# A change to a kernel

A Trainium2 kernel in raw Bass for eight cores. Each change is traced through the code before it is run; then its result is given, and at the end why.

## The inputs

From the reference program:

~~~python
D_MODEL = 2048
BATCH = 4
SEQ = 2048
DEPTH = 1
DEC_BATCH = 128
DEC_SEQ = 8
PAST_LEN = 16384
PAGE_SIZE = 128
N_META = 16
CONV_W = 3
D_CONV = D_MODEL // 2
GLA_HEADS = 4
GLA_DK = (D_MODEL // 2) // GLA_HEADS
GLA_DV = D_MODEL // GLA_HEADS
GATE_RANK = 16
GATE_TAU = 16.0
GLA_CHUNK = 16
D_FF = 5632
EPS = 1e-6
SPLIT_SIZES = (D_CONV, D_CONV, D_CONV,
               GLA_HEADS * GLA_DK, GLA_HEADS * GLA_DK,
               GLA_HEADS * GLA_DV, GLA_HEADS * GLA_DV,
               GATE_RANK, D_MODEL, D_MODEL)
IN_COLS = sum(SPLIT_SIZES)
SPLIT_POINTS = tuple(int(p) for p in np.cumsum(SPLIT_SIZES)[:-1])
kernel_name = "hybrid_conv_gla_convffn_step"
def setup_inputs(seed: int = 0) -> dict:
    key = jax.random.key(seed)
    ks = jax.random.split(key, 24)
    nrm = jax.random.normal
    f32 = jnp.float32
    return {
        "x_prompt": nrm(ks[0], (BATCH, SEQ, D_MODEL), f32),
        "x_sample": nrm(ks[1], (DEC_BATCH, DEC_SEQ, D_MODEL), f32),
        "state_conv": nrm(ks[2], (DEPTH, DEC_BATCH, CONV_W - 1, D_CONV), f32) * 0.5,
        "state_gla": nrm(ks[3], (DEPTH, DEC_BATCH, GLA_HEADS, GLA_DK, GLA_DV), f32) * 0.05,
        "state_ffn_conv": nrm(ks[4], (DEPTH, DEC_BATCH, CONV_W - 1, D_FF), f32),
        "meta_tokens": nrm(ks[5], (N_META, D_MODEL), f32),
        "norm_mix_g": 1.0 + 0.02 * nrm(ks[6], (DEPTH, D_MODEL), f32),
        "w_in": nrm(ks[7], (DEPTH, D_MODEL, IN_COLS), f32) * D_MODEL ** -0.5,
        "conv_mix_w": nrm(ks[8], (DEPTH, CONV_W, D_CONV), f32) * CONV_W ** -0.5,
        "w_conv_out": nrm(ks[9], (DEPTH, D_CONV, D_MODEL), f32) * D_CONV ** -0.5,
        "w_gate_up": nrm(ks[10], (DEPTH, GATE_RANK, GLA_HEADS * GLA_DK), f32) * GATE_RANK ** -0.5,
        "b_gate": 0.1 * nrm(ks[11], (DEPTH, GLA_HEADS * GLA_DK), f32),
        "gla_norm_g": 1.0 + 0.02 * nrm(ks[12], (DEPTH, GLA_DV), f32),
        "w_gla_out": nrm(ks[13], (DEPTH, GLA_HEADS * GLA_DV, D_MODEL), f32) * (GLA_HEADS * GLA_DV) ** -0.5,
        "w_o": nrm(ks[14], (DEPTH, D_MODEL, D_MODEL), f32) * D_MODEL ** -0.5,
        "norm_ffn_g": 1.0 + 0.02 * nrm(ks[15], (DEPTH, D_MODEL), f32),
        "w_ffn_up": nrm(ks[16], (DEPTH, D_MODEL, 2 * D_FF), f32) * D_MODEL ** -0.5,
        "ffn_conv_w": nrm(ks[17], (DEPTH, CONV_W, D_FF), f32) * CONV_W ** -0.5,
        "ffn_conv_b": 0.02 * nrm(ks[18], (DEPTH, D_FF), f32),
        "w_ffn_down": nrm(ks[19], (DEPTH, D_FF, D_MODEL), f32) * D_FF ** -0.5,
        "final_norm_g": 1.0 + 0.02 * nrm(ks[20], (D_MODEL,), f32),
    }
~~~

## The kernel

This version passes the check below. Parts that the changes do not touch are left out, as marked.

~~~python
import contextlib
import numpy as np
import concourse.bass as bass
import concourse.mybir as mybir
from concourse.bass_utils import run_bass_kernel_spmd
F32 = mybir.dt.float32
BF16 = mybir.dt.bfloat16
AF = mybir.ActivationFunctionType
ALU = mybir.AluOpType
AX = mybir.AxisListType
D = 2048
KC = 16
DFF = 5632
FC = 44
DCV = 1024
LEAD = 16
NPO = LEAD + 1024
NS = 128
T = NPO + NS
TP = 1024
EPS = 1e-6
H0 = 14
TH = T - H0
NT_ALL = [(0, 390), (390, 389), (779, 389)]
# ... lines 25 to 27 left out
NT_PRE = [(0, 512), (512, 512)]
CH_OWN = [(0, LEAD)] + [(LEAD + i * 128, 128) for i in range(8)]
CH_PRE = [(i * 128, 128) for i in range(8)]
SAMPLE = (NPO, NS)
TILES_OWN = CH_OWN + [SAMPLE]
OUT_TILES = [(LEAD + i * 128, 128) for i in range(9)]
NSLOT = 4
SLOT = 4096
NCOL = 34
FPARTS = [12, 12, 12, 8]
NAS = 14
SR_G, SR_V, SR_C, SR_A = 0.34, 0.34, 0.30, 0.30
O_CB, O_CC, O_CH, O_Q, O_K, O_V, O_G, O_ALR, O_GA, O_GB = 0, 1024, 2048, 3072, 4096, 5120, 7168, 9216, 9232, 11280
C_GMIX, C_GFFN, C_GGLA, C_CW, C_FW, C_FB = 0, 16, 32, 36, 60, 192
NCST = 236
NOSYNC_SAME = ("pe",)
class _Op:
    __slots__ = ("eng", "fn", "deps", "sig", "sigcnt", "lane", "lanecnt", "is_dma", "ph")
    def __init__(self, eng, fn, is_dma=False, lane=None):
        self.eng = eng
        self.fn = fn
        self.deps = []
        self.sig = False
        self.sigcnt = 0
        self.lane = lane
        self.lanecnt = 0
        self.is_dma = is_dma
class Prog:
    ENGS = ("pe", "act", "dve", "pool", "sp")
    COMPUTE = ("pe", "act", "dve", "pool")
    def __init__(self, nc):
        self.nc = nc
        self.ops = {e: [] for e in self.ENGS}
        self.last_w = {}
        self.readers = {}
        self.lane_cnt = {}
        self.lane_last = {}
        self.rng = {}
        self.over = {}
        self.phase = "init"
        self.scopes = False
    def reg(self, key, lo, hi):
        old = self.rng.get(key)
        if old == (lo, hi):
            return
        assert old is None, key
        self.rng[key] = (lo, hi)
        mine = []
        for k, (a, b) in self.rng.items():
            if k != key and a < hi and lo < b:
                mine.append(k)
                self.over[k].append(key)
        self.over[key] = mine
    def _track(self, o, reads, writes):
        o.ph = self.phase
        deps = {}
        def add(d):
            if d is not None and d is not o:
                deps[id(d)] = d
        for r in reads:
# ... lines 88 to 90 left out
        for w in writes:
# ... lines 92 to 94 left out
            for k in self.over.get(w, ()):
# ... lines 96 to 98 left out
                a, b = self.rng[k]
                if self.rng[w][0] <= a and b <= self.rng[w][1]:
                    self.last_w.pop(k, None)
                    self.readers.pop(k, None)
# ... lines 103 to 109 left out
    def op(self, eng, fn, reads=(), writes=()):
        o = _Op(eng, fn)
        self._track(o, reads, writes)
        self.ops[eng].append(o)
        return o
    def dma(self, eng, fn, lane, reads=(), writes=()):
        o = _Op(eng, fn, is_dma=True, lane=lane)
        self.lane_cnt[lane] = self.lane_cnt.get(lane, 0) + 1
        o.lanecnt = self.lane_cnt[lane]
        self.lane_last[lane] = o
        self._track(o, reads, writes)
        self.ops[eng].append(o)
        return o
    def barrier(self):
        lasts = []
        for e in self.ENGS:
            for o in reversed(self.ops[e]):
                if not o.is_dma and o.fn is not None:
                    lasts.append(o)
                    break
# ... lines 130 to 137 left out
    def emit(self):
        nc = self.nc
        for e in self.ENGS:
            for o in self.ops[e]:
                for d in o.deps:
                    if d.is_dma:
                        continue
                    if d.eng == o.eng and not o.is_dma and d.eng in NOSYNC_SAME:
                        continue
                    d.sig = True
# ... lines 148 to 154 left out
        with contextlib.ExitStack() as st:
            sem_e = {e: st.enter_context(nc.semaphore("s_" + e)) for e in self.COMPUTE}
            sem_l = {l: st.enter_context(nc.semaphore("l%d" % i)) for i, l in enumerate(lanes)}
            block = st.enter_context(nc.Block())
            handles = {"pe": block.tensor, "act": block.scalar, "dve": block.vector,
                       "pool": block.gpsimd, "sp": block.sync}
            def make(e):
                ops = self.ops[e]
                def body(eng):
                    known = {}
                    cur = [None, None]
                    for o in ops:
                        if self.scopes and o.ph != cur[0]:
                            if cur[0] is not None:
                                nc.leave_named_scope(cur[0], cur[1], False)
                            cur[0] = o.ph
                            cur[1] = nc.enter_named_scope(o.ph, False)[0]
                        need = {}
                        for d in o.deps:
                            if d.is_dma:
                                k, v = ("l", d.lane), 16 * d.lanecnt
                            else:
                                if d.eng == e and not o.is_dma and e in NOSYNC_SAME:
                                    continue
                                if not d.sig:
                                    continue
                                k, v = ("e", d.eng), d.sigcnt
# ... lines 182 to 191 left out
                        if o.is_dma:
                            ins.then_inc(sem_l[o.lane], 16)
                        elif o.sig:
                            ins.then_inc(sem_e[e], 1)
                    if e == "sp":
                        for l in lanes:
                            eng.wait_ge(sem_l[l], 16 * self.lane_cnt[l])
                    if self.scopes and cur[0] is not None:
                        nc.leave_named_scope(cur[0], cur[1], False)
                return body
            for e in self.ENGS:
                handles[e](make(e))
def fparts():
    out, c = [], 0
    for n in FPARTS:
        out.append((c, n))
        c += n
    return out
def ffn_order():
    parts = fparts()
    seq = []
    for p, (c0, n) in enumerate(parts):
        for q in range(n // 2):
            if p and q == 1:
                seq.append(("down", p - 1))
            seq.append(("up", p, c0 // 2 + q))
    seq.append(("down", len(parts) - 1))
    return seq
def weight_plan():
# ... lines 221 to 252 left out
def ring_slots(pl):
    out, pos = [], 0
    for (_, _, kcn, _, ncol) in pl:
        need = -(-kcn * ncol // SLOT)
        if pos % NSLOT + need > NSLOT:
            pos += NSLOT - pos % NSLOT
        out.append([(pos + q) % NSLOT for q in range(need)])
        pos += need
    return out
def plan_offsets(pl):
    offs, o = [], 0
    for (_, _, kcn, _, ncol) in pl:
        offs.append(o)
        o += 128 * kcn * ncol
    return offs, o
def build_nc(scopes=False):
# ... lines 269 to 271 left out
    def din(name, shape):
        return nc.dram_tensor(name, shape, F32, kind="ExternalInput").ap()
    def dout(name, shape):
        return nc.dram_tensor(name, shape, F32, kind="ExternalOutput").ap()
    xo = din("xo", [T, D])
    xp = din("xp", [TP, D])
    wflat = din("wflat", [nw])
    wg_d = din("wg", [16, 1024])
    bg_d = din("bg", [128, 8])
    walr_d = din("walr", [128, 256])
# ... lines 282 to 297 left out
    P = Prog(nc)
    P.scopes = scopes
    es = contextlib.ExitStack()
    def sb(name, shape, dt=F32):
        return es.enter_context(nc.sbuf_tensor("sb_sb_" + name, shape, dt))
    def mm(out, lhsT, rhs, start, stop, r, w):
        P.op("pe", lambda e: e.matmul(out, lhsT=lhsT, rhs=rhs, start=start, stop=stop), reads=r, writes=w)
    def tr(out, in_, ident, r, w):
        P.op("pe", lambda e: e.transpose(out, in_, ident), reads=r, writes=w)
    def act(out, in_, func, r, w, bias=None, scale=None, accum=None):
        kw = {}
        if bias is not None:
            kw["bias"] = bias
        if scale is not None:
            kw["scale"] = scale
        if accum is not None:
            kw["accum_out"] = accum
        P.op("act", lambda e: e.activation(out=out, in_=in_, func=func, **kw), reads=r, writes=w)
    def tt(out, in0, in1, op, r, w, eng="dve"):
        P.op(eng, lambda e: e.tensor_tensor(out=out, in0=in0, in1=in1, op=op), reads=r, writes=w)
    def ts(out, in0, s1, op0, r, w, s2=None, op1=None, eng="dve"):
        if op1 is None:
            P.op(eng, lambda e: e.tensor_scalar(out=out, in0=in0, scalar1=s1, scalar2=None, op0=op0), reads=r, writes=w)
        else:
            P.op(eng, lambda e: e.tensor_scalar(out=out, in0=in0, scalar1=s1, scalar2=s2, op0=op0, op1=op1),
                 reads=r, writes=w)
    def stt(out, in0, scalar, in1, op0, op1, r, w):
        P.op("dve", lambda e: e.scalar_tensor_tensor(out=out, in0=in0, scalar=scalar, in1=in1, op0=op0, op1=op1),
             reads=r, writes=w)
    def cp(out, in_, r, w, eng="dve"):
        P.op(eng, lambda e: e.tensor_copy(out=out, in_=in_), reads=r, writes=w)
    def memset(ap, val, w, eng="pool"):
        P.op(eng, lambda e: e.memset(ap, val), writes=w)
    ulane = {"n": 0}
    def dma(out, in_, lane, r=(), w=(), eng="sp"):
        if lane is None:
            ulane["n"] += 1
            lane = ("u", ulane["n"])
        P.dma(eng, lambda e: e.dma_start(out=out, in_=in_), lane=lane, reads=r, writes=w)
    ps = es.enter_context(nc.psum_tensor("ps", [128, 8, 512], F32))
# ... lines 338 to 351 left out
    PSB = lambda b: ("ps", b)
    arena_start = (nc.sbuf_base + 63) // 64 * 64
    ARF = nc.sbuf_top - arena_start - 128
    es.enter_context(nc.sbuf_tensor("sb_fence", [128, ARF // 4], F32))
    AR = (ARF - NSLOT * SLOT * 2) // 64 * 64
# ... lines 357 to 360 left out
    def AT(name, shape, dt, off, key=None, keys=None):
        nbytes = int(np.prod(shape[1:])) * (4 if dt == F32 else 2)
        assert off % 32 == 0 and off + nbytes <= AR, (name, off, nbytes, AR)
        cnt["n"] += 1
        if key is not None:
            P.reg(key, off, off + nbytes)
        if keys is not None:
            step = nbytes // len(keys)
            for i_, k_ in enumerate(keys):
                P.reg(k_, off + i_ * step, off + (i_ + 1) * step)
        return nc.alloc_sbuf_tensor_at("a%d_%s" % (cnt["n"], name), shape, dt, offset=arena_start + off)
    class Bump:
        def __init__(self, off, limit=None):
            self.off = off
            self.limit = limit
        def __call__(self, name, shape, dt=F32, key=None, keys=None):
            nbytes = int(np.prod(shape[1:])) * (4 if dt == F32 else 2)
            o = (self.off + 63) // 64 * 64
            self.off = o + nbytes
            if self.limit is not None:
                assert self.off <= self.limit, (name, self.off, self.limit)
            return AT(name, shape, dt, o, key, keys)
    BIGB = 16 * T * 2
    R0, R1, R2 = 0, BIGB, 2 * BIGB
    HB = 4 * TH * 2
    O_MT = [R1 + (HB * (h_ + 1) + 31) // 32 * 32 for h_ in range(4)]
    O_AB = (O_MT[3] + 8192 + 63) // 64 * 64
    SMPB = 31616
    O_SMP = (AR - SMPB) // 64 * 64
# ... lines 390 to 393 left out
    NTK = ["nT"] + [("nT", i_) for i_ in range(10)]
# ... lines 395 to 397 left out
    A = tA("Ao", [128, 2, T], F32, keys=[("A", 0), ("A", 1)])
    B = tA("Bo", [128, 2, T], F32, keys=[("B", 0), ("B", 1)])
    W6 = tA("W6", [96, 1024], BF16, key="W6")
    O_A6 = (tA.off + 63) // 64 * 64
    A6 = tA("A6", [96, T], BF16)
    wg = tA("wg", [16, 1024], F32, key="wg")
    O_VS = tA.off - 4096
    rm = tA("rmo", [128, T], BF16, key="rm")
    O_LATE = tA.off
    tL = Bump(O_LATE, O_SMP)
    KE = tL("KE", [128, 2, T], BF16, keys=[("KE", 0), ("KE", 1)])
    QE = tL("QE", [128, 2, T], BF16, key="QEall")
    U = tL("U", [128, 2, 512], F32, keys=[("U", 0), ("U", 1)])
# ... lines 411 to 417 left out
    QX = [tS("QX%d" % i, [128, 2, 248], BF16, key=("QX", i)) for i in range(2)]
    KX = [tS("KX%d" % i, [128, 128], BF16, key=("KX", i)) for i in range(2)]
# ... lines 420 to 431 left out
    O_KDT = O_LATE + 8 * D * 2
    KDt = AT("KDt", [128, 8, 1024], BF16, O_KDT, keys=[("KDt", 0), ("KDt", 1)])
    O_X0 = O_KDT + 16384
    O_PU = O_AB + D * 4
# ... lines 436 to 442 left out
    alrp = AT("alrp", [16, TP], F32, R0, keys=[("alrp", 0), ("alrp", 1)])
    wsp = [AT("wsp%d" % i, [16, 1024], BF16, O_X0 + D * 4 + 2048 * i, key=("wsp", i)) for i in range(2)]
    alr = AT("alro", [16, T], F32, O_PU, key="alr")
    osp = [AT("osp%d" % i, [16, T], BF16, O_PU + 4 * T + 2 * T * i) for i in range(2)]
# ... lines 447 to 450 left out
    assert 8 * T <= 4 * T * 4 - D * 4
    def split3(v, kv, hi, khi, lo, klo, c0, c1):
        act(hi[0:16, c0:c1], v[0:16, c0:c1], AF.Copy, [kv], [khi])
        tt(v[0:16, c0:c1], v[0:16, c0:c1], hi[0:16, c0:c1], ALU.subtract, [kv, khi], [kv])
        cp(lo[0][0:16, c0:c1], v[0:16, c0:c1], [kv], [klo[0]])
        tt(v[0:16, c0:c1], v[0:16, c0:c1], lo[0][0:16, c0:c1], ALU.subtract, [kv, klo[0]], [kv])
        cp(lo[1][0:16, c0:c1], v[0:16, c0:c1], [kv], [klo[1]])
    def spread(dst, kd, lo, klo, order, c0, c1):
        for i_, q_ in enumerate(order):
            s_, k_ = (dst, kd) if q_ == 0 else (lo[q_ - 1], klo[q_ - 1])
            dma(dst[16 * (i_ + 1):16 * (i_ + 2), c0:c1], s_[0:16, c0:c1], None, r=[k_], w=[(kd, i_)])
    W6K = ["W6"] + [("W6", i_) for i_ in range(5)]
    def A6K(i):
        return [("A6", i)] + [(("A6", i), i_) for i_ in range(5)]
    def nTk(i):
        t0, tn = NT_ALL[i]
        return ["nT"] + [("nT", k_) for k_, (a_, n_) in enumerate(TILES_OWN) if a_ < t0 + tn and t0 < a_ + n_]
    xbo = [O_X0, O_AB, O_KDT, O_KDT + 8192, R1]
    xb = [AT("xb%d" % i, [128, D], F32, o, key=("xb", i)) for i, o in enumerate(xbo)]
# ... lines 470 to 473 left out
    def load_x(i):
        if i < len(xsrc):
            src, t0, n = xsrc[i]
            dma(xb[xbuf[i]][0:n, :], src[t0:t0 + n, :], ("x", i), w=[("xb", xbuf[i])])
# ... lines 478 to 480 left out
    load_x(1)
    dma(wg[0:16, :], wg_d[0:16, :], None, w=["wg"])
    dma(bg[:], bg_d, None, w=["bg"])
    for i_ in range(2, 5):
# ... lines 485 to 489 left out
    cp(identb[:], identf[:], ["identf"], ["identb"])
    memset(ones[:], 1.0, ["ones"], eng="dve")
    rslots = ring_slots(pl)
    wstate = {"next_dma": 0, "next_use": 0, "released": 0}
# ... lines 494 to 501 left out
            holder[q] = i
        src = wflat[offs[i]:offs[i] + 128 * n].rearrange("(p n) -> p n", p=128)
        for c0 in range(0, n, 2048):
            c1 = min(n, c0 + 2048)
            dma(ring[:, s * SLOT + c0:s * SLOT + c1], src[:, c0:c1], ("w", s), r=[("xb", 2 + i)] if i < 2 else [],
                w=[("ring", s + c0 // SLOT)], eng="pool")
    def prefetch():
        wstate["released"] = wstate["next_use"]
        while wstate["next_dma"] < len(pl):
            if any(holder.get(q, -1) >= wstate["released"] for q in rslots[wstate["next_dma"]]):
                break
            issue_block_dma()
    def view_block(i):
        (_, _, kcn, _, ncol) = pl[i]
        s = rslots[i][0]
        v = ring[:, s * SLOT:s * SLOT + kcn * ncol].rearrange("p (k n) -> p k n", k=kcn)
        return v, [("ring", q) for q in rslots[i]]
    def next_block():
        i = wstate["next_use"]
        if wstate["next_dma"] <= i:
            prefetch()
        wstate["next_use"] += 1
        assert wstate["next_dma"] > i
        return view_block(i)
    prefetch()
    rot3 = {"b": 0}
    def dbank():
        rot3["b"] = (rot3["b"] + 1) % 3
        return rot3["b"]
    BP, BO, BT, BS = (3, 4), 5, 6, 7
    def grp(bank, M, N, lhs, rhs, kcn, reads):
        for kc in range(kcn):
            mm(ps[0:M, bank, 0:N], lhs(kc), rhs(kc), kc == 0, kc == kcn - 1, reads, [PSB(bank)])
    def grp4(bank, M, N, lhs, rhs, reads):
        for kc in range(KC):
            j = kc % 4
            mm(ps[32 * j:32 * j + M, bank, 0:N], lhs(kc), rhs(kc), kc < 4, kc >= KC - 4, reads, [PSB(bank)])
    def sum4(bank, M, N, tmp, ktmp, out, kout):
        cp(tmp, ps[0:M, bank, 0:N], [PSB(bank)], ktmp)
        for j in range(1, 4):
            o_, k_ = (out, kout) if j == 3 else (tmp, ktmp)
            tt(o_, tmp, ps[32 * j:32 * j + M, bank, 0:N], ALU.add, ktmp + [PSB(bank)], k_)
    def cgrp(blk, rk, j, src, skeys, t0, tn, kcn=16):
        bank = dbank()
        grp(bank, 128, tn, lambda kc: blk[:, kc, j * 128:(j + 1) * 128], lambda kc: src[:, kc, t0:t0 + tn],
            kcn, rk + skeys)
        return bank
    def norm1(i, xn, kn):
        src, t0, n = xsrc[i]
        kx, x = ("xb", xbuf[i]), xb[xbuf[i]]
        act(xn[0:n], x[0:n, :], AF.Square, [kx], [kn, ("st1", i)], accum=st1[0:n, i, 0:1])
        act(st1[0:n, i, 1:2], st1[0:n, i, 0:1], AF.Ln, [("st1", i)], [("st1a", i)], scale=1.0 / D, bias=EPS)
        act(st1[0:n, i, 2:3], st1[0:n, i, 1:2], AF.Exp, [("st1a", i)], [("st1b", i)], scale=-0.5)
        ts(xn[0:n], x[0:n, :], st1[0:n, i, 2:3], ALU.mult, [kx, ("st1b", i)], [kn])
    def norm2h(xn, kn, n, dst, dkeys, half):
        bank = 6 + half
        for k8 in range(8):
            kc = half * 8 + k8
            tr(psb[:, bank, k8 * 128:k8 * 128 + n], xn[0:n, kc * 128:(kc + 1) * 128],
               identb[0:n, 0:n], [kn, "identb"], [PSB(bank)])
        gview = cst[:, C_GMIX + half * 8:C_GMIX + half * 8 + 8].unsqueeze(2).to_broadcast([128, 8, n])
        pview = psb[:, bank, 0:1024].rearrange("p (k t) -> p k t", k=8)[:, :, 0:n]
        tt(dst(half), pview, gview, ALU.mult, [PSB(bank), "cst"], dkeys)
    def pre1(i):
        norm1(i, xnp[:, i, :], ("xnp", i))
        load_x({0: 5, 1: 6, 4: 7, 5: 8, 6: 9}.get(i, 99))
    def pre2(i, half):
        hf, q = i // 4, i % 4
        norm2h(xnp[:, i, :], ("xnp", i), 128,
               lambda half: npT[:, hf, half * 8:half * 8 + 8, q * 128:(q + 1) * 128], [("npT", hf)], half)
    def own1(i):
        norm1(8 + i, xno[i % 2][:, :], ("xno", i % 2))
        load_x(8 + i + 2)
    def own2(i, half):
        t0, n = TILES_OWN[i]
        norm2h(xno[i % 2][:, :], ("xno", i % 2), n,
               lambda half: nT[:, half * 8:half * 8 + 8, t0:t0 + n], [("nT", i)], half)
    def alr_pre(hf):
        bank = dbank()
        grp4(bank, 16, 512, lambda kc: alrw[:, kc, :], lambda kc: npT[:, hf, kc, :], ["alrw", ("npT", hf)])
        al_ = alrp[0:16, hf * 512:(hf + 1) * 512]
        sum4(bank, 16, 512, al_, [("alrp", hf)], al_, [("alrp", hf)])
    units = [(hf, h, dk) for hf in range(2) for h in range(4) for dk in range(2)]
    def logit_pre(u):
        hf, h, dk = units[u]
        b, c = u % 3, 2 * h + dk
        a, bb = Apre[b], Bpre[b]
        lb = (3, 5)[u % 2]
        mm(ps[:, lb, :], wg[0:16, c * 128:(c + 1) * 128], alrp[0:16, hf * 512:(hf + 1) * 512], True, True,
           ["wg", ("alrp", hf)], [PSB(lb)])
        if hf == 0:
            memset(a[:, 0:1], 0.0, [("Ap", b)], eng="dve")
        else:
            cp(a[:, 0:1], carry[:, c:c + 1], [("carry", c)], [("Ap", b)])
        act(a[:, 1:513], ps[:, lb, :], AF.Exp, [PSB(lb), "bg"], [("Ap", b)], scale=-1.0, bias=bg[:, c:c + 1])
        act(a[:, 1:513], a[:, 1:513], AF.Ln, [("Ap", b)], [("Ap", b)], bias=1.0)
        P.op("dve", lambda e: e.tensor_tensor_scan(
            out=bb[:, 0:513], data0=ones[:], data1=a[:, 0:513], initial=0.0, op0=ALU.mult, op1=ALU.add),
            reads=[("Ap", b), "ones"], writes=[("Bp", b)])
        if hf == 0:
            cp(carry[:, c:c + 1], bb[:, 512:513], [("Bp", b)], [("carry", c)])
    def decay_pre(u):
        b = u % 3
        a, bb = Apre[b], Bpre[b]
        act(a[:, 0:512], bb[:, 0:512], AF.Exp, [("Bp", b)], [("Ap", b)], scale=-1.0 / 16)
    def kd_tr(u):
        hf, h, dk = units[u]
        b, c = u % 2, 2 * h + dk
        for q in range(4):
            tr(psb[:, 4, q * 128:(q + 1) * 128], KDp[b][:, q * 128:(q + 1) * 128], identb[:, :],
               [("KDp", b), "identb"], [PSB(4)])
        act(KDt[:, hf * 4:hf * 4 + 4, c * 128:(c + 1) * 128], psb[:, 4, 0:512].rearrange("p (q k) -> p q k", q=4),
            AF.Copy, [PSB(4)], [("KDt", hf)])
    pre1(0)
    for i_ in range(4):
        pre2(i_, 0)
        if i_ < 3:
            pre1(i_ + 1)
        pre2(i_, 1)
    ts(bg[:], bg[:], -1.0, ALU.mult, ["bg"], ["bg"])
    alr_pre(0)
    logit_pre(0)
    logit_pre(1)
    decay_pre(0)
    aux = {0: [lambda: pre1(4), lambda: pre1(5), lambda: pre2(4, 0)], 1: [lambda: pre2(4, 1)],
           2: [lambda: pre1(6), lambda: pre2(5, 0)], 3: [lambda: pre2(5, 1), lambda: pre1(7)],
           4: [lambda: pre2(6, 0)], 5: [lambda: pre2(6, 1), lambda: pre2(7, 0)],
           6: [lambda: pre2(7, 1)], 13: [lambda: own1(0)], 15: [lambda: own1(1)]}
    for u, (hf, h, dk) in enumerate(units):
        if u == 7:
            alr_pre(1)
        if u + 2 < len(units):
            if u not in (6, 7):
                logit_pre(u + 2)
            if u == 7:
                logit_pre(8)
                logit_pre(9)
        kblk, kk = view_block(h)
        bank = dbank()
        grp(bank, 128, 512, lambda kc: kblk[:, kc, dk * 128:(dk + 1) * 128], lambda kc: npT[:, hf, kc, :], 16,
            kk + [("npT", hf)])
        if u + 1 < len(units):
            decay_pre(u + 1)
        if u > 0:
            kd_tr(u - 1)
        tt(KDp[u % 2][:, :], ps[:, bank, :], Apre[u % 3][:, 0:512], ALU.mult, [PSB(bank), ("Ap", u % 3)], [("KDp", u % 2)])
        if hf == 1 and dk == 1:
            wstate["next_use"] = h + 1
            prefetch()
        for f_ in aux.get(u, []):
            f_()
    kd_tr(len(units) - 1)
    P.phase = "P2"
    def rm_init():
        memset(rm[:], 1.0, ["rm"], eng="dve")
        memset(rm[:, 0:1], 0.0, ["rm"], eng="dve")
        memset(rm[:, LEAD:NPO:128], 0.0, ["rm"], eng="dve")
        memset(rm[:, NPO:T:8], 0.0, ["rm"], eng="dve")
    def gate_steps(h):
        out = []
        def lg(dk, i):
            def f():
                t0, tn = NT_ALL[i]
                bank = dbank()
                c = 2 * h + dk
                mm(ps[:, bank, 0:tn], W6[0:96, c * 128:(c + 1) * 128], A6[0:96, t0:t0 + tn], True, True,
                   W6K + A6K(i), [PSB(bank)])
                act(A[:, dk, t0:t0 + tn], ps[:, bank, 0:tn], AF.Exp, [PSB(bank), "bg"], [("A", dk)],
                    scale=-1.0, bias=bg[:, c:c + 1])
            return f
        def s1(dk):
            def f():
                act(A[:, dk, :], A[:, dk, :], AF.Ln, [("A", dk)], [("A", dk)], bias=1.0)
                P.op("dve", lambda e: e.tensor_tensor_scan(
                    out=B[:, dk, :], data0=rm[:], data1=A[:, dk, :], initial=0.0, op0=ALU.mult, op1=ALU.add),
                    reads=[("A", dk), "rm"], writes=[("B", dk)])
            return f
        def s2(dk):
            def f():
                act(A[:, dk, :], B[:, dk, :], AF.Exp, [("B", dk)], [("A", dk)], scale=1.0 / 16)
                act(B[:, dk, :], B[:, dk, :], AF.Exp, [("B", dk)], [("B", dk)], scale=-1.0 / 16)
                cp(dl[h % 2][:, dk, 0:1], B[:, dk, LEAD - 1:LEAD], [("B", dk)], [("dl", h % 2)])
                cp(dl[h % 2][:, dk, 1:9], B[:, dk, LEAD + 127:NPO:128], [("B", dk)], [("dl", h % 2)])
                cp(dls[h % 3][:, dk, :], B[:, dk, NPO + 7:T:8], [("B", dk)], [("dls", h % 3)])
            return f
        for dk in range(2):
            out += [lg(dk, 0), lg(dk, 1)]
        for dk in range(2):
            out += [lg(dk, 2), s1(dk)]
        out += [s2(0), s2(1)]
        return out
    def alr_own(i):
        t0, tn = NT_ALL[i]
        bank = dbank()
        grp4(bank, 16, tn, lambda kc: alrw[:, kc, :], lambda kc: nT[:, kc, t0:t0 + tn], ["alrw"] + nTk(i))
        al_ = alr[0:16, t0:t0 + tn]
        sum4(bank, 16, tn, al_, ["alr"], al_, ["alr"])
        split3(alr, "alr", A6, ("A6", i), osp, [("osp", 0, i), ("osp", 1, i)], t0, t0 + tn)
        spread(A6, ("A6", i), osp, [("osp", 0, i), ("osp", 1, i)], [1, 2, 0, 1, 0], t0, t0 + tn)
    msteps = []
    for i_ in range(10):
        msteps.append([lambda i=i_: own2(i, 0)])
        msteps.append([lambda i=i_: own2(i, 1)] + ([lambda i=i_: own1(i + 2)] if i_ + 2 < 10 else []))
    base_ = len(msteps)
    msteps[8].append(rm_init)
    for i_, k_ in ((2, 10), (1, 7), (0, 4)):
        msteps.insert(base_ - 20 + 2 * k_, [lambda i=i_: alr_own(i)])
    def w_split():
        split3(wg, "wg", W6, "W6", wsp, [("wsp", 0), ("wsp", 1)], 0, 1024)
        spread(W6, "W6", wsp, [("wsp", 0), ("wsp", 1)], [0, 0, 1, 1, 2], 0, 1024)
    msteps[base_ - 11].append(w_split)
    msteps += [[f_] for f_ in gate_steps(0)]
    for _r in range(2):
        for f_ in msteps.pop(0):
            f_()
    for m in range(32):
        dc, kh = m // 2, m % 2
        bank = dbank()
        grp(bank, 128, 512, lambda tl: xnp[:, tl, dc * 128:(dc + 1) * 128], lambda tl: KDt[:, tl, kh * 512:(kh + 1) * 512],
            8, [("xnp", t_) for t_ in range(8)] + [("KDt", 0), ("KDt", 1)])
        for q in range(2):
            h = 2 * kh + q
            gm = cst[:, C_GMIX + dc:C_GMIX + dc + 1]
            if kh == 0:
                act(Mt[h][:, dc, :], ps[:, bank, q * 256:(q + 1) * 256], AF.Copy, [PSB(bank), "cst"], [("Mt", h)], scale=gm)
            else:
                ts(Mt[h][:, dc, :], ps[:, bank, q * 256:(q + 1) * 256], gm, ALU.mult, [PSB(bank), "cst"], [("Mt", h)])
        for _r in range(2 if len(msteps) > 32 - m else 1):
            if msteps:
                for f_ in msteps.pop(0):
                    f_()
    while msteps:
        for f_ in msteps.pop(0):
            f_()
    P.phase = "P3"
    dma(gnb[:], gnb_d, None, w=["gnb"])
    sv_ = seqmt[:, :].rearrange("p (g j r) -> p g j r", g=2, j=2)
    tt(seqpt[:, :].rearrange("p (g r) -> p g r", g=2), sv_[:, :, 0, :], sv_[:, :, 1, :], ALU.add, ["seqmt"], ["seqpt"])
    for i_ in range(2):
        memset(QX[i_][:], 0.0, [("QX", i_)], eng="dve")
    def ep_a(n, obank, b):
        act(ogs[b][0:n, :], ps[0:n, obank, :], AF.Square, [PSB(obank)], [("og", b), ("ost", b)], accum=ost[0:n, b, 0:1])
        act(ost[0:n, b, 1:2], ost[0:n, b, 0:1], AF.Ln, [("ost", b)], [("ost1", b)], scale=1.0 / 512, bias=EPS)
        act(ost[0:n, b, 2:3], ost[0:n, b, 1:2], AF.Exp, [("ost1", b)], [("ost2", b)], scale=-0.5)
    def ep_og(n, obank, b):
        stt(ogs[b][0:n, :], ps[0:n, obank, :], ost[0:n, b, 2:3], gnb[0:n, :], ALU.mult, ALU.mult,
            [PSB(obank), ("ost2", b), "gnb"], [("og", b)])
    def ep_b(h, t0, n, b):
        for c in range(4):
            tr(psb[:, BT, c * 128:c * 128 + n], ogs[b][0:n, c * 128:(c + 1) * 128], identb[0:n, 0:n],
               [("og", b), "identb"], [PSB(BT)])
        f = max(0, H0 - t0)
        pview = psb[:, BT, 0:512].rearrange("p (c t) -> p c t", c=4)[:, :, f:n]
        ov = ogT[:, 4 * h:4 * h + 4, t0 + f - H0:t0 + n - H0]
        tt(ov, pview, ov, ALU.mult, [PSB(BT), ("ogT", h)], [("ogT", h)])
    smp = {"n": 0, "ready": 0, "loaded": 0, "ep": None}
    def smp_ep(force=False):
        if smp["ep"] is None:
            return
        h, k = smp["ep"]
        if k > 0 and not force:
            smp["ep"] = (h, k - 1)
            return
        ep_b(h, NPO, 128, 1)
        smp["ep"] = None
    def smp_pair(n):
        i = n % 16
        p_, dk = i // 2, i % 2
        g, r = p_ // 4, p_ % 4
        return n // 16, i, p_, dk, 2 * g, r, [8 * g + r, 8 * g + 4 + r]
    def smp_load(n):
        if n < 64 and n == smp["loaded"]:
            h, i, p_, dk, q0, r, ss = smp_pair(n)
            dma(S0[n % 3][:, :, :], sgla[ss[0]:ss[1] + 1:4, h, dk].rearrange("j p n -> p j n"), ("s0", n % 3),
                w=[("S0", n % 3)])
            smp["loaded"] = n + 1
    def smp_prep(n):
        h, i, p_, dk, q0, r, ss = smp_pair(n)
        st, b = h % 3, n % 2
        cp(QX[b][:, :, 120:128],
           QEs[st][:, dk, :].rearrange("p (q t) -> p q t", q=4)[:, q0:q0 + 2, 8 * r:8 * r + 8],
           [("QEs", st)], [("QX", b)])
        ts(KX[b][:, :], kTs[st][:, dk * 128:(dk + 1) * 128], seqpt[:, p_:p_ + 1], ALU.mult,
           [("kTs", st), "seqpt"], [("KX", b)])
        act(S0b[b][:, :, :], S0[n % 3][:, :, :], AF.Copy, [("S0", n % 3)], [("S0b", b)])
    def smp_step():
        n = smp["n"]
        if n >= 64 or smp["ready"] <= n // 16:
            return False
        h, s, p_, dk, q0, r, ss = smp_pair(n)
        st, b = h % 3, n % 2
        if s == 0:
            smp_load(n)
            smp_load(n + 1)
            smp_prep(n)
        for j in range(2):
            t0 = 32 * (q0 + j)
            mm(ps[:, BP[j], :], KX[b][t0:t0 + 32, :], vts[st][t0:t0 + 32, :], True, True,
               [("KX", b), ("vts", st)], [PSB(BP[j])])
        for j in range(2):
            t0 = 32 * (q0 + j)
            mm(ps[t0:t0 + 32, BS, :], QX[b][:, j, 120 - 8 * r:152 - 8 * r], S0b[b][:, j, :], r == 0 and dk == 0, False,
               [("QX", b), ("S0b", b)], [PSB(BS)])
        if s == 15:
            mm(ps[:, BS, :], atts[st][:, :], vts[st][:, :], False, True, [("atts", st), ("vts", st)], [PSB(BS)])
        if s < 15:
            smp_prep(n + 1)
        for j in range(2):
            stt(S0[n % 3][:, j, :], S0[n % 3][:, j, :], dls[st][:, dk, ss[j]:ss[j] + 1], ps[:, BP[j], :],
                ALU.mult, ALU.add, [("S0", n % 3), ("dls", st), PSB(BP[j])], [("S0", n % 3)])
        dma(o_glas[ss[0]:ss[1] + 1:4, h, dk].rearrange("j p n -> p j n"), S0[n % 3][:, :, :], ("so", n % 3),
            r=[("S0", n % 3)])
        smp_load(n + 2)
        if s == 15:
            ep_a(128, BS, 1)
            ep_og(128, BS, 1)
            smp["ep"] = (h, 3)
        smp["n"] = n + 1
        return True
    acc = {"v": 0.0}
    def smp_tick(rate):
        smp_ep()
        acc["v"] += rate
        while acc["v"] >= 1.0:
            acc["v"] -= 1.0
            smp_step()
    def qkeys(t0, n):
        return [("QE", i) for i, (a_, b_) in enumerate(NT_ALL) if a_ < t0 + n and t0 < a_ + b_] + ["QEall"]
    def chain_step(h, ci):
        nch = len(CH_OWN)
        if ci < nch:
            t0, n = CH_OWN[ci]
            for dk in range(2):
                mm(ps[:, BP[dk], :], kT[0:n, ci, dk * 128:(dk + 1) * 128], vt[0:n, ci, :], True, True,
                   [("kT", ci), ("vt", ci)], [PSB(BP[dk])])
            if ci >= 1:
                ep_b(h, CH_OWN[ci - 1][0], CH_OWN[ci - 1][1], 0)
            mm(ps[0:n, BO, :], attma[0:n, ci, 0:n], vt[0:n, ci, :], True, False, [("attm", ci), ("vt", ci)], [PSB(BO)])
            for dk in range(2):
                mm(ps[0:n, BO, :], QE[:, dk, t0:t0 + n], Sbf[:, dk, :], False, dk == 1,
                   qkeys(t0, n) + [("Sbf", dk)], [PSB(BO)])
            for dk in range(2):
                sc = 1.0 if ci == 0 else dl[h % 2][:, dk, ci - 1:ci]
                stt(U[:, dk, :], U[:, dk, :], sc, ps[:, BP[dk], :], ALU.mult, ALU.add,
# ... lines 846 to 852 left out
            if ci == nch - 1:
                dma(o_glap[h].rearrange("d p n -> p d n"), U[:, :, :], "gp", r=[("U", 0), ("U", 1)])
        elif ci == nch:
            ep_b(h, CH_OWN[ci - 1][0], CH_OWN[ci - 1][1], 0)
    NCHS = len(CH_OWN) + 1
    def prep_steps(h):
        st = h % 3
        def trs(tiles):
            def f():
                for q, ti in enumerate(tiles):
                    t0, n = CH_OWN[ti]
                    for dk in range(2):
                        tr(psb[0:n, BT, q * 256 + dk * 128:q * 256 + (dk + 1) * 128], KE[:, dk, t0:t0 + n], identb[:, :],
                           [("KE", dk), "identb"], [PSB(BT)])
                n = CH_OWN[tiles[0]][1]
                act(kT[0:n, tiles[0]:tiles[-1] + 1, :],
                    psb[0:n, BT, 0:256 * len(tiles)].rearrange("p (q k) -> p q k", q=len(tiles)),
                    AF.Copy, [PSB(BT)], [("kT", t_) for t_ in tiles])
            return f
        def sc(tiles):
            def f():
                for q, ti in enumerate(tiles):
                    t0, n = CH_OWN[ti]
                    for dk in range(2):
                        mm(ps[0:n, BT, q * 128:q * 128 + n], KE[:, dk, t0:t0 + n], QE[:, dk, t0:t0 + n], dk == 0, dk == 1,
                           [("KE", dk)] + qkeys(t0, n), [PSB(BT)])
                n = CH_OWN[tiles[0]][1]
                m_ = len(tiles)
                tt(attma[0:n, tiles[0]:tiles[-1] + 1, 0:n],
                   ps[0:n, BT, :].rearrange("p (q t) -> p q t", q=4)[:, 0:m_, 0:n],
                   maskp[0:n, 0:n].unsqueeze(1).to_broadcast([n, m_, n]), ALU.mult,
                   [PSB(BT), "maskp"], [("attm", t_) for t_ in tiles])
            return f
        def smp_kd():
            cp(QEs[st][:, :, :], QE[:, :, NPO:T], qkeys(NPO, NS), [("QEs", st)])
            for dk in range(2):
                tt(kds[:, dk, :].rearrange("p (s t) -> p s t", s=16),
                   KE[:, dk, NPO:T].rearrange("p (s t) -> p s t", s=16),
                   dls[st][:, dk, :].unsqueeze(2).to_broadcast([128, 16, 8]), ALU.mult,
                   [("KE", dk), ("dls", st)], ["kds"])
        def smp_tr():
            for dk in range(2):
                tr(psb[:, BT, dk * 128:(dk + 1) * 128], kds[:, dk, :], identb[:, :], ["kds", "identb"], [PSB(BT)])
            act(kTs[st][:, :], psb[:, BT, 0:256], AF.Copy, [PSB(BT)], [("kTs", st)])
        def smp_sc():
            for dk in range(2):
                mm(ps[:, BT, 0:128], KE[:, dk, NPO:T], QE[:, dk, NPO:T], dk == 0, dk == 1,
                   [("KE", dk)] + qkeys(NPO, NS), [PSB(BT)])
            tt(atts[st][:, :], ps[:, BT, 0:128], masks[:, :], ALU.mult, [PSB(BT), "masks"], [("atts", st)])
        return [smp_kd, trs([1, 2, 3, 4]), sc([1, 2, 3, 4]), trs([5, 6, 7, 8]), sc([5, 6, 7, 8]), trs([0]), sc([0]),
                smp_tr, smp_sc]
    def G_groups(h):
        def f(blk, rk, j, c, i):
            t0, tn = NT14[i]
            bank = cgrp(blk, rk, j, nT, NTK, t0, tn)
            act(ogT[:, 4 * h + c, t0 - H0:t0 - H0 + tn], ps[:, bank, 0:tn], AF.Silu, [PSB(bank)], [("ogT", h)])
        for g2 in range(2):
            blk, rk = next_block()
            for j in range(2):
                for i in range(3):
                    f(blk, rk, j, 2 * g2 + j, i)
                    yield
            prefetch()
    def K_groups(h):
        blk, rk = next_block()
        for dk in range(2):
            for i, (t0, tn) in enumerate(NT_ALL):
                bank = cgrp(blk, rk, dk, nT, NTK, t0, tn)
                tt(KE[:, dk, t0:t0 + tn], ps[:, bank, 0:tn], A[:, dk, t0:t0 + tn], ALU.mult,
                   [PSB(bank), ("A", dk)], [("KE", dk)])
                yield
        prefetch()
    def Q_groups(h):
        blk, rk = next_block()
        for i, (t0, tn) in enumerate(NT_ALL):
            for dk in range(2):
                bank = cgrp(blk, rk, dk, nT, NTK, t0, tn)
                stt(QE[:, dk, t0:t0 + tn], ps[:, bank, 0:tn], 1.0 / 16, B[:, dk, t0:t0 + tn], ALU.mult, ALU.mult,
                    [PSB(bank), ("B", dk)], [("QE", i)])
                yield
        prefetch()
# ... lines 934 to 957 left out
    for h in range(4):
# ... lines 959 to 963 left out
        for gen in (K_groups(h), Q_groups(h)):
            for _ in gen:
                if h > 0 and ci < NCHS:
                    chain_step(h - 1, ci)
                    ci += 1
# ... lines 969 to 971 left out
        if h < 3:
            gs_ = gate_steps(h + 1)
            mix = []
            while todo or gs_:
                if gs_:
                    mix.append(gs_.pop(0))
# ... lines 978 to 981 left out
        for _ in V_groups(h):
            for _r in range(2 if len(todo) > 11 - k_ else 1):
                if todo:
                    todo.pop(0)()
# ... lines 986 to 997 left out
    LU = NPO - H0
# ... lines 999 to 1005 left out
    MB = 16 * TH * 2
    O5 = R2 + MB
    O_CB = (O5 + 4 * TH * 2 + 4 * 64 + 63) // 64 * 64
    cbuc = AT("cbuc", [128, 8, TH], BF16, O_CB, keys=[("cbuc", c) for c in range(8)])
    CBK = [("cbuc", c) for c in range(8)]
    assert O_CB + 8 * TH * 2 <= O_SMP, (O_CB, O_SMP)
    dma(stl[:, :], sconv, None, w=["stl"])
    def conv3(dst, src, LP, wcol, key_src, key_dst):
        regs = [(src[:, 0:LP + 2], dst[:, 0:LP], LP, None),
                (src[:, LP + 2:LP + 162].rearrange("p (s t) -> p s t", s=16),
                 dst[:, LP:LP + NS].rearrange("p (s t) -> p s t", s=16), 8, 16)]
        for (sv, dv, L, ns) in regs:
            def sl(k):
                return sv[:, k:k + L] if ns is None else sv[:, :, k:k + L]
            ts(dv, sl(0), cst[:, wcol:wcol + 1], ALU.mult, [key_src, "cst"], [key_dst])
            stt(dv, sl(1), cst[:, wcol + 1:wcol + 2], dv, ALU.mult, ALU.add, [key_src, "cst", key_dst], [key_dst])
            stt(dv, sl(2), cst[:, wcol + 2:wcol + 3], dv, ALU.mult, ALU.add, [key_src, "cst", key_dst], [key_dst])
    tick4 = {"ci": 0}
    def tick(r):
        if tick4["ci"] < NCHS:
            chain_step(3, tick4["ci"])
            tick4["ci"] += 1
        else:
            smp_tick(r)
    for c2 in range(4):
# ... lines 1031 to 1043 left out
        for j in range(2):
# ... lines 1045 to 1047 left out
            for i, (t0, tn) in enumerate(NT12):
                bank = cgrp(blk, rk, j, nT, NTK, t0, tn)
                pn = min(tn, NPO - t0)
                tt(ue[j][:, t0 - 12:t0 - 12 + pn], ps[:, bank, 0:pn], ccs[j][:, t0 - 12:t0 - 12 + pn], ALU.mult,
                   [PSB(bank), ("ccs", j)], [("ue", j)])
                if pn < tn:
                    tt(ues[:, :, 2:10], ps[:, bank, pn:tn].rearrange("p (s t) -> p s t", s=16),
                       ccs[j][:, NPO - 12:T - 12].rearrange("p (s t) -> p s t", s=16), ALU.mult,
                       [PSB(bank), ("ccs", j)], [("ue", j)])
                tick(SR_C)
# ... lines 1058 to 1071 left out
    NTH = [(t0 - H0, tn) for (t0, tn) in NT14]
    for c in range(8):
        bank = dbank()
# ... lines 1075 to 1081 left out
    O_CT = (t5.off + 63) // 64 * 64
# ... lines 1083 to 1105 left out
    ZSZ = D * 4
    ZOFF = [R1, R1 + ZSZ, 55872, 55872 + ZSZ]
    O_Z4 = (O_CT + 4 * TH + 63) // 64 * 64
    ZOFF += [O_Z4 + ZSZ * i for i in range(5)]
    O_XN = O_Z4 + 5 * ZSZ
    z = [AT("z%d" % i, [128, D], F32, o, key=("z", i)) for i, o in enumerate(ZOFF)]
    def load_z(i):
        t0, n = OUT_TILES[i]
        dma(z[i][:, :], xo[t0:t0 + n, :], ("z", i), w=[("z", i)])
# ... lines 1115 to 1139 left out
    for i in range(4):
        load_z(i)
    dma(xh[:, :], xo[H0:LEAD, :], None, w=["xh"])
    TILES6 = [(2, xh, "xh", 0)] + [(128, z[i], ("z", i), 2 + 128 * i) for i in range(9)]
    rot = {"b": 0}
    def bank_of(nb):
        b = rot["b"] % nb
        rot["b"] += 1
        return b
    def norm6_a(k):
        n, zt, kz, i0 = TILES6[k]
        b = k % 2
        kst = ("st6", k)
        P.op("dve", lambda e: e.tensor_reduce(out=st6[0:n, k, 4:5], in_=st6[0:n, k, 0:4], op=ALU.add, axis=AX.X),
             reads=[kst], writes=[("st6b", k)])
        act(st6[0:n, k, 5:6], st6[0:n, k, 4:5], AF.Ln, [("st6b", k)], [("st6c", k)], scale=1.0 / D, bias=EPS)
        act(st6[0:n, k, 6:7], st6[0:n, k, 5:6], AF.Exp, [("st6c", k)], [("st6d", k)], scale=-0.5)
        act(xn[b][0:n, :], zt[0:n, :], AF.Copy, [kz, ("st6d", k)], [("xn", b)], scale=st6[0:n, k, 6:7])
# ... lines 1158 to 1190 left out
    O_ACT = R2
    actb = AT("actb", [128, NAS, 1152], BF16, O_ACT, keys=[("actb", i) for i in range(NAS)])
    O_F = O_ACT + NAS * 1152 * 2
# ... lines 1194 to 1198 left out
    LG = 1024
# ... lines 1200 to 1207 left out
    GCT = [(0, 383), (383, 768), (768, 1152)]
    for q, (a_, b_) in enumerate(GCT):
        P.reg(("gc", q), o_ + a_ * 4, o_ + b_ * 4)
    NP = max(FPARTS)
# ... lines 1212 to 1217 left out
    def load_spg(p):
        if p < len(parts):
            c0, n = parts[p]
            dma(spg[p % 2][:, 0:n, :], sffn[:, c0:c0 + n, :], ("spg", p % 2), w=[("spg", p % 2)])
    NTA = [(t0 - H0, tn) for (t0, tn) in NT16]
    def group(bank, blk, rk, j, kcn, kc_src, src, src_keys, t0, tn):
        for kc in range(kcn):
            mm(ps[:, bank, 0:tn], blk[:, kc, j * 128:(j + 1) * 128], src[:, kc, t0:t0 + tn],
               kc == 0, kc == kcn - 1, rk + src_keys, [PSB(bank)])
    def n2k(t0, tn):
        return ["n2T"] + [("n2T", k) for k, (n, _, _, i0) in enumerate(TILES6) if i0 < t0 + tn and t0 < i0 + n]
    def a_grp(blk, rk, j, i, nb=8):
        t0, tn = NTA[i]
        bank = bank_of(nb)
        group(bank, blk, rk, j, 16, None, n2T, n2k(t0, tn), t0, tn)
        act(a_sb[j][:, i * 384:i * 384 + tn], ps[:, bank, 0:tn], AF.Copy, [PSB(bank)], [("a_sb", j)])
    def up(p, c2, first=False):
# ... lines 1235 to 1261 left out
                def sl(k):
                    return sv[:, :, k:k + L] if smp_ else sv[:, k:k + L]
# ... lines 1264 to 1266 left out
        def silu_t(j, c, i):
            a_, b_ = GCT[i]
            act(gc[:, a_:b_], gc[:, a_:b_], AF.Silu, [("gc", i), "cst"], [("gc", i)], bias=cst[:, C_FB + c:C_FB + c + 1])
            tt(actb[:, c % NAS, a_:b_], gc[:, a_:b_], a_sb[j][:, a_:b_], ALU.mult,
               [("gc", i), ("a_sb", j)], [("actb", c % NAS)])
        prev = None
        for j in range(2):
# ... lines 1274 to 1277 left out
            for i, (t0, tn) in enumerate(NTH):
# ... lines 1279 to 1285 left out
                conv_t(j, c, i)
                if prev is not None:
                    silu_t(*prev)
                prev = (j, c, i)
# ... lines 1290 to 1296 left out
    def down_k(blk, rk, p, ti, bank, k0, k1):
        c0, n = parts[p]
        for kc in range(k0, k1):
            s = (c0 + kc) % NAS
            mm(ps[:, bank, :], actb[:, s, ti * 128:(ti + 1) * 128], blk[:, kc, :],
               kc == 0, kc == n - 1, rk + [("actb", s)], [PSB(bank)])
    def down_mm(blk, rk, p, ti, g, last, bank=None):
# ... lines 1304 to 1309 left out
        zs = z[ti][:, g * 512:(g + 1) * 512]
        if not last:
            tt(zs, zs, ps[:, bank, :], ALU.add, [("z", ti), PSB(bank)], [("z", ti)])
            return
        tt(zs, zs, ps[:, bank, :], ALU.add, [("z", ti), PSB(bank)], [("zb", ti, g)])
        act(junk[:, :], zs, AF.Square, [("zb", ti, g)], ["junk", ("st8", ti)], accum=st8[:, ti, g:g + 1])
    def final_a(ti):
        P.op("dve", lambda e: e.tensor_reduce(out=st8[:, ti, 4:5], in_=st8[:, ti, 0:4], op=ALU.add, axis=AX.X),
             reads=[("st8", ti)], writes=[("st8b", ti)])
        act(st8[:, ti, 5:6], st8[:, ti, 4:5], AF.Ln, [("st8b", ti)], [("st8c", ti)], scale=1.0 / D, bias=EPS)
        act(st8[:, ti, 6:7], st8[:, ti, 5:6], AF.Exp, [("st8c", ti)], [("st8d", ti)], scale=-0.5)
    def final_b(ti, halves=(0, 1)):
        for hf in halves:
            zs = z[ti][:, hf * 1024:(hf + 1) * 1024]
            stt(zs, zs, st8[:, ti, 6:7], gfin[:, hf * 1024:(hf + 1) * 1024], ALU.mult, ALU.mult,
                [("zb", ti, 2 * hf), ("zb", ti, 2 * hf + 1), ("st8d", ti), "gfin"], [("zf", ti, hf)])
            dma(y[ti * 128:(ti + 1) * 128, hf * 1024:(hf + 1) * 1024], zs, None, r=[("zf", ti, hf)])
    load_spg(0)
    load_spg(1)
    for item in ffn_order():
# ... lines 1330 to 1332 left out
        p = item[1]
        if p < len(parts) - 1:
            for g in range(4):
                blk, rk = next_block()
# ... lines 1337 to 1339 left out
        else:
            dma(gfin[:, :], gfin_d, None, w=["gfin"])
            for g in range(1):
# ... lines 1343 to 1348 left out
                for ti in range(9):
                    down_mm(blk, rk, p, ti, g, True, held[ti] if ti < len(held) else None)
                prefetch()
            rest = [next_block() for _ in range(3)]
            for ti in range(9):
                for g in range(1, 4):
                    down_mm(rest[g - 1][0], rest[g - 1][1], p, ti, g, True)
                    if g == 1 and ti >= 1:
                        final_a(ti - 1)
                if ti >= 1:
# ... lines 1359 to 1365 left out
_NC_CACHE = {}
def _layout_block(Wm, kc0, kcn, col0, ncol):
    sub = Wm[kc0 * 128:(kc0 + kcn) * 128, col0:col0 + ncol]
    return np.ascontiguousarray(sub.reshape(kcn, 128, ncol).transpose(1, 0, 2)).reshape(128, kcn * ncol)
def kernel(x_prompt, x_sample, state_conv, state_gla, state_ffn_conv, meta_tokens,
# ... lines 1371 to 1374 left out
    A_ = lambda a: np.asarray(a, dtype=f32)
# ... lines 1376 to 1381 left out
    for (name, kc0, kcn, col0, ncol), o in zip(pl, offs):
        wflat[o:o + 128 * kcn * ncol] = _layout_block(mats[name], kc0, kcn, col0, ncol).reshape(-1)
    wg = np.ascontiguousarray(A_(w_gate_up)[0])
    walr = _layout_block(mats["w_in"], 0, 16, O_ALR, 16)
    def pp(v, nch):
        return np.ascontiguousarray(A_(v).reshape(nch, 128).T)
# ... lines 1388 to 1408 left out
    for c in range(8):
# ... lines 1410 to 1412 left out
        xp_c = hp_pad[base:base + TP][::-1]
        own = hp_pad[base + TP:base + TP + NPO]
        xo_c = np.concatenate([own, x_sample[16 * c:16 * c + 16].reshape(NS, D)], axis=0)
        in_maps.append({
            "xo": np.ascontiguousarray(xo_c), "xp": np.ascontiguousarray(xp_c), "wflat": wflat,
            "wg": wg, "sgla": np.ascontiguousarray(A_(state_gla)[0, 16 * c:16 * c + 16].reshape(16, 4, 2, 128, 512)),
            "sconv": np.ascontiguousarray(A_(state_conv)[0, 16 * c:16 * c + 16].reshape(32, DCV)),
            "sffn": np.ascontiguousarray(A_(state_ffn_conv)[0, 16 * c:16 * c + 16].reshape(32, FC, 128).transpose(2, 1, 0)),
# ... lines 1421 to 1423 left out
    if _NC_CACHE.get("prep_only"):
        return in_maps
    if "nc" not in _NC_CACHE:
        _NC_CACHE["nc"] = build_nc()
    res = run_bass_kernel_spmd(_NC_CACHE["nc"], in_maps, core_ids=list(range(8))).results
# ... lines 1429 to 1451 left out
~~~

## The check

Each version is built for the chip and then run in the instruction-level simulator with its race detector on. The run must end, and the outputs must be finite and agree with the reference within bounds. A version can fail by a data race, a semaphore race, a deadlock, NaN or inf, wrong values, a read of memory that it has not written, or a refusal by the build. The simulator fills memory that was never written with NaN and refuses most reads of bytes that still belong to an earlier tile.

## Change 1, to the kernel above

~~~diff
--- before.py
+++ after.py
@@ -619,27 +619,36 @@
             pre1(i_ + 1)
         pre2(i_, 1)
     ts(bg[:], bg[:], -1.0, ALU.mult, ["bg"], ["bg"])
+    def rm_init():
+        memset(rm[:], 1.0, ["rm"], eng="dve")
+        memset(rm[:, 0:1], 0.0, ["rm"], eng="dve")
+        memset(rm[:, LEAD:NPO:128], 0.0, ["rm"], eng="dve")
+        memset(rm[:, NPO:T:8], 0.0, ["rm"], eng="dve")
+    def w_split():
+        split3(wg, "wg", W6, "W6", wsp, [("wsp", 0), ("wsp", 1)], 0, 1024)
+        spread(W6, "W6", wsp, [("wsp", 0), ("wsp", 1)], [0, 0, 1, 1, 2], 0, 1024)
     alr_pre(0)
-    logit_pre(0)
-    logit_pre(1)
-    decay_pre(0)
-    aux = {0: [lambda: pre1(4), lambda: pre1(5), lambda: pre2(4, 0)], 1: [lambda: pre2(4, 1)],
-           2: [lambda: pre1(6), lambda: pre2(5, 0)], 3: [lambda: pre2(5, 1), lambda: pre1(7)],
+    aux = {0: [lambda: pre1(4), lambda: pre1(5)], 1: [lambda: pre2(4, 0)], 2: [lambda: pre2(4, 1), lambda: pre1(6)],
+           3: [lambda: pre2(5, 0), lambda: pre2(5, 1), lambda: pre1(7)],
            4: [lambda: pre2(6, 0)], 5: [lambda: pre2(6, 1), lambda: pre2(7, 0)],
-           6: [lambda: pre2(7, 1)], 13: [lambda: own1(0)], 15: [lambda: own1(1)]}
+           6: [lambda: pre2(7, 1)], 10: [rm_init], 13: [lambda: own1(0)], 15: [lambda: own1(1), w_split]}
     for u, (hf, h, dk) in enumerate(units):
         if u == 7:
             alr_pre(1)
-        if u + 2 < len(units):
-            if u not in (6, 7):
-                logit_pre(u + 2)
-            if u == 7:
-                logit_pre(8)
-                logit_pre(9)
+        if u + 2 < len(units) and u not in (0, 6, 7):
+            logit_pre(u + 2)
         kblk, kk = view_block(h)
         bank = dbank()
         grp(bank, 128, 512, lambda kc: kblk[:, kc, dk * 128:(dk + 1) * 128], lambda kc: npT[:, hf, kc, :], 16,
             kk + [("npT", hf)])
+        if u == 0:
+            logit_pre(0)
+            logit_pre(1)
+            decay_pre(0)
+            logit_pre(2)
+        elif u == 7:
+            logit_pre(8)
+            logit_pre(9)
         if u + 1 < len(units):
             decay_pre(u + 1)
         if u > 0:
@@ -652,11 +661,6 @@
             f_()
     kd_tr(len(units) - 1)
     P.phase = "P2"
-    def rm_init():
-        memset(rm[:], 1.0, ["rm"], eng="dve")
-        memset(rm[:, 0:1], 0.0, ["rm"], eng="dve")
-        memset(rm[:, LEAD:NPO:128], 0.0, ["rm"], eng="dve")
-        memset(rm[:, NPO:T:8], 0.0, ["rm"], eng="dve")
     def gate_steps(h):
         out = []
         def lg(dk, i):
@@ -703,13 +707,8 @@
         msteps.append([lambda i=i_: own2(i, 0)])
         msteps.append([lambda i=i_: own2(i, 1)] + ([lambda i=i_: own1(i + 2)] if i_ + 2 < 10 else []))
     base_ = len(msteps)
-    msteps[8].append(rm_init)
     for i_, k_ in ((2, 10), (1, 7), (0, 4)):
         msteps.insert(base_ - 20 + 2 * k_, [lambda i=i_: alr_own(i)])
-    def w_split():
-        split3(wg, "wg", W6, "W6", wsp, [("wsp", 0), ("wsp", 1)], 0, 1024)
-        spread(W6, "W6", wsp, [("wsp", 0), ("wsp", 1)], [0, 0, 1, 1, 2], 0, 1024)
-    msteps[base_ - 11].append(w_split)
     msteps += [[f_] for f_ in gate_steps(0)]
     for _r in range(2):
         for f_ in msteps.pop(0):
@@ -722,7 +721,7 @@
         for q in range(2):
             h = 2 * kh + q
             gm = cst[:, C_GMIX + dc:C_GMIX + dc + 1]
-            if kh == 0:
+            if kh == 0 or q == 0:
                 act(Mt[h][:, dc, :], ps[:, bank, q * 256:(q + 1) * 256], AF.Copy, [PSB(bank), "cst"], [("Mt", h)], scale=gm)
             else:
                 ts(Mt[h][:, dc, :], ps[:, bank, q * 256:(q + 1) * 256], gm, ALU.mult, [PSB(bank), "cst"], [("Mt", h)])
~~~

### Trace

1. The diff, hunk by hunk.
- Hunk 1a: `rm_init` and `w_split` are defined before the unit loop. They touch `rm`, `wg`, `W6`, `wsp[0..1]` and five spread DMAs.
- Hunk 1b: `logit_pre(0)`, `logit_pre(1)`, `decay_pre(0)` and `logit_pre(2)` move after the K `grp` of u=0. `logit_pre(8)` and `logit_pre(9)` move after the `grp` of u=7. They touch banks 3/5, `Apre`, `Bpre` and `carry`.
- Hunk 1c: in `aux`, `pre2(4,0)`, `pre2(4,1)` and `pre2(5,0)` run one unit later and `pre1(6)` follows `pre2(4,1)`. `rm_init` runs at u=10 and `w_split` at u=15.
- Hunk 2: the old `rm_init` definition is removed.
- Hunk 3: `rm_init` and `w_split` leave `msteps`.
- Hunk 4: the `Mt` evacuation for kh=1, q=0 moves from a VectorE `ts` to a ScalarE `act`. It reads `ps[:, bank, 0:256]`, bank in 0..2.

2. Logit order. Before the change, u=0 issued logit 0, logit 1, decay 0, logit 2, grp, decay 1. It now issues grp, logit 0, logit 1, decay 0, logit 2, decay 1.
- `grp` uses `dbank()` (0..2) and logits use `lb` 3 or 5, so the banks are disjoint.
- The `dbank()` call sequence is unchanged.
- `tt(KDp[0], ps[:, bank], Apre[0][:, 0:512])` still follows `decay_pre(0)`.
- Middle trip u=3: `logit_pre(5)` writes `Apre[2]`, last read by the `tt` of u=2. This is unchanged.
- u=7: `alr_pre(1)`, grp, logit 8 (b=2), logit 9 (b=0), `decay_pre(8)` (b=2), then `tt` reading `Apre[1]`. No buffer is overwritten early.
- `carry` column c is written by logits 0..7 before logits 8..15 read it.
- The last logit, 15, is issued at u=13.

3. The `aux` shift. `pre2(4,0)` at u=1 follows `pre1(4)` at u=0, and `pre2(6,0)` at u=4 follows `pre1(6)` at u=2. All eight half-writes of `("npT", 1)` are issued by the end of u=6, before `alr_pre(1)` at u=7. The `pre1` order 4, 5, 6, 7 is kept, so the `load_x` sequence is the same. Banks 6 and 7 are still written and read under `PSB(bank)`.

4. Does `w_split` destroy `wg` before its last reader? `split3` runs `tt(v, v, hi, ALU.subtract)` in place on `wg`. The readers are the `mm` calls in `logit_pre`, the last at u=13. `w_split` is issued at u=15 with write key `"wg"`, and those matmuls list `"wg"` as a read. The write comes after them under the same key.

5. Where does `wsp` lie? `O_X0 + D*4 + 2048*i` puts it just past `xb[0]`, which covers `O_X0` to `O_X0+8192`. It is registered as `("wsp", i)`. `KDt` ends at `O_X0`, so the `KDt` write of `kd_tr(15)`, issued after `w_split`, does not touch it. The definitions of `xno`, `Apre`, `Bpre`, `KDp` and `npT` are in left-out lines, so their overlap with `wsp` cannot be formed.

6. Where do `W6` and `rm` lie? With T=1168, `A` and `B` take 9344 bytes each, 18688 together.
- Taking `tA` to start at `O_AB`, `W6` is at +18688 (2048 bytes), `A6` at +20736 (2336), `wg` at +23104 (4096) and `rm` at +27200 (2336).
- `xb[1]` covers +0..8192. The assert `8*T <= 16*T - D*4` bounds the `O_PU` region at +18688.
- `wg` is live from the start of the kernel until `w_split` at u=15, between `A6` and `rm`. No contiguous pre-phase buffer spans it.
- `xnp` fills `O_LATE` to `O_KDT`, going by `8 * D * 2`. It therefore starts after `rm`.
- The start of `tA` and the pre-phase buffers are left out. The printed lines show no live buffer over `W6` or `rm`.

7. First reads of the moved writes. `rm` is first read by the scan in `s1`, under key `"rm"`, in `gate_steps(0)`, after u=10. The four memsets are on VectorE, which is outside `NOSYNC_SAME`, so same-key dependencies get semaphores. Their neighbours are the `KDp` `tt` before and the logit 13 ops after, on other keys. `W6` rows 0:16 are written under `"W6"` and rows 16:96 under `("W6", 0..4)`. `lg` reads `W6K`, which names all six keys. Each spread DMA takes its own lane `("u", n)`, and the number of lanes, hence semaphores, is unchanged. The removed `msteps` appends carried no waits beyond their keys. `len(msteps)` stays 20+3+10=33 because both were appends to existing entries, so pacing is the same.

8. Hunk 4, operands. A ScalarE Copy from PSUM with pointer scale `gm` is the form already used for kh=0. It is legal: ScalarE reads PSUM at fp32 and writes `Mt[2]` in SBUF.

9. Hunk 4, engines per bank.
- Before: m=0 (kh=0) gave act, act, and m=1 (kh=1) gave ts, ts. Each bank was read by one engine.
- After: m=0 is still act, act. At m=1, q=0 is ScalarE reading `ps[:, bank, 0:256]` into `Mt[2]`, and q=1 is VectorE reading `ps[:, bank, 256:512]` into `Mt[3]`.
- The same split occurs at m=3, …, 31, sixteen times. Each pair shares one bank and all 128 partitions.

10. Does anything order the two reads? Both list `[PSB(bank), "cst"]` as reads, and their writes are `("Mt", 2)` and `("Mt", 3)`.
- `O_MT` spaces the heads by HB = 4·1154·2 = 9232 bytes against a size of 8192, so the writes do not overlap.
- Both ops depend on the last matmul of `grp` and are released by the same `s_pe` count.
- Nothing is issued between them, since the `msteps` pop comes after the q loop.
- The printed `mm`, `act` and `ts` helpers pass the keys as given and do not turn a PSUM read into a write.
- The read branch of `_track` is left out, as are lines 338 to 351 just before `PSB`. No printed line makes a reader wait on a reader.

11. Does it matter on disjoint columns? The Trainium skill, "PSUM — Partial Sum Buffer", states that any two of TensorE, ScalarE and VectorE on one bank × quadrant at once raise `PSUM_COLLISION`. It includes read against read, and disjoint columns of the bank. It also warns that guarding must be by bank, not by address. The pair at m=1 fits that case exactly.

12. Printed two-engine reads of one bank elsewhere are ordered by data. `ep_a` (ScalarE) and `ep_og` (VectorE) read `obank`, but `ep_og` reads `("ost2", b)`, which follows the ScalarE read. The new pair has no such link. That the old code split engines by kh, a whole bank each, is consistent with keeping readers apart.

13. Weighing. Steps 2 to 4 and 7 close on printed lines, taking the left-out part of `_track` to order each write against the other accesses under its key. Steps 5 and 6 leave an overlap of `wsp`, `W6` or `rm` possible only through unseen buffers. Registered keys would order such an overlap, so it would not show as a race, and nothing printed supports it. The unordered ScalarE and VectorE reads of one PSUM bank exist on every schedule from m=1 onward. The doubt is whether the unseen part of `_track` serialises PSUM readers, which would let the version pass. The forecast is a PSUM bank conflict reported at the first odd m of the `Mt` loop.

Verdict before the run: it fails with a data race (chance of passing: 36 in 100).

### Result

The version failed with a data race.

~~~text
PsumBankConflict: PSUM bank conflict (core 0): DVE READ(ps) and the earlier Activation READ(ps) both use PSUM bank 2, partitions 0-31, and nothing orders them: the earlier instruction is Activation instruction #101 and engine DVE is only synchronized with Activation instructions through #98.
Prior Instruction I-16380 : ACT Activation out=[dt.bfloat16@a6_Mt2_49_set:[[4096, 128], [1, 256]]] in=[dt.float32@ps_set+1024:[[4096, 128], [1, 256]], 0, dt.float32@sb_sb_cst_set:[[236, 128], [1, 1]], 0] func=ActivationFunctionType.Copy  update:S[s_act]++1
Current Instruction I-19350 : DVE TensorScalarPtr out=[dt.bfloat16@a7_Mt3_50_set:[[4096, 128], [1, 256]]] in=[dt.float32@ps_set+1280:[[4096, 128], [1, 256]], dt.float32@sb_sb_cst_set:[[236, 128], [1, 1]]] op0=AluOpType.mult reverse0=False op1=AluOpType.bypass reverse1=False apply_transpose=False is_tensor_scalar_addr=False is_scalar_tensor_tensor=False is_tensor_tensor_scan=False negate_second_output=False  update:S[s_dve]++1
~~~

## Trying a fix

Steps 9 to 11 found it: at m=1 Activation reads `ps_set+1024` into Mt2 and DVE reads `ps_set+1280` into Mt3, both in bank 2, unordered (#101 against #98). The repair can order the pair. Writing `PSB(bank)` in the `ts` does so and keeps the engine split.

~~~diff
--- before.py
+++ after.py
@@ -725,5 +725,5 @@
                 act(Mt[h][:, dc, :], ps[:, bank, q * 256:(q + 1) * 256], AF.Copy, [PSB(bank), "cst"], [("Mt", h)], scale=gm)
             else:
-                ts(Mt[h][:, dc, :], ps[:, bank, q * 256:(q + 1) * 256], gm, ALU.mult, [PSB(bank), "cst"], [("Mt", h)])
+                ts(Mt[h][:, dc, :], ps[:, bank, q * 256:(q + 1) * 256], gm, ALU.mult, [PSB(bank), "cst"], [("Mt", h), PSB(bank)])
         for _r in range(2 if len(msteps) > 32 - m else 1):
             if msteps:
~~~

The `ts` now counts as a writer of the bank, so it waits for the `act` that read it, and the bank's next matmul waits for the `ts`. All waits point backwards in issue order, so no deadlock arises, and no semaphore or byte is added. The remaining risk is a fault hidden so far: the earlier `w_split` writes `wsp` before `kd_tr(15)` reads `KDp`, whose place is left out. That risk is small. Chance of passing: 87 in 100.

The patched version passed the check.

The run confirms the one-line repair and shows no fault from the `wsp` and `KDp` risk, which the forecast rested on left-out places; the patched version was not run on a chip. That a write key makes the `ts` wait for an earlier reader rests on the left-out write branch of `_track`, lines 92 to 94; the pass bears it out. The patch cures the fault by a real wait of VectorE for ScalarE in each odd `m`. It keeps the change whole and gives up only the overlap of the two reads within one bank. The moved hunks were not tested alone.

## Why change 1 failed

The rule comes from the Trainium skill, "PSUM — Partial Sum Buffer": two engines may not access one bank × 32-partition quadrant at once, even read against read on disjoint columns. Before the change `if kh == 0:` gave both halves of a bank to one engine. On a chip the harm comes whenever the reads overlap: status 1004 and mostly wrong read data.

The trace in hindsight. Steps 9 to 11 decided it, with the right cause.

Step 10 is false in "spaces the heads by HB = 4·1154·2 = 9232 bytes". Rounding to 32 puts `O_MT[2]` and `O_MT[3]` at 27712 and 36928 past `R1`, 9216 apart. That still exceeds 8192, so the conclusion holds. Step 9 miscounts in "at m=3, …, 31, sixteen times": those are fifteen values of m, sixteen only with m=1.

Step 10 rested on the left-out read branch of `_track`; the first result shows that it does not order these two readers. Steps 5 and 6 rested on left-out buffers and an assumed start of `tA`. The patched version keeps the moved `w_split` and `rm_init` and passes, so the simulator finds no overlap fault there.

To carry over. When a change rebalances PSUM evacuation between ScalarE and VectorE, check whether both engines now read the same bank and quadrant with only read keys in common. Disjoint columns do not make that safe.
